# A change to a kernel

A Trainium2 kernel in raw Bass. Each change is traced through the code before it is run; then its result is given, and at the end why.

## The inputs

From the reference program:

~~~python
D_MODEL = 1024
BATCH = 1
SEQ = 256
DEPTH = 2
HEAD_DIM = 64
N_HEADS = D_MODEL // HEAD_DIM
D_MIX = N_HEADS * HEAD_DIM
H_A = N_HEADS // 2
H_B = N_HEADS - H_A
H_C = N_HEADS // 2
H_D = N_HEADS - H_C
D_FF = 256 * ((8 * D_MODEL + 3 * 256 - 1) // (3 * 256))
FFN_RES_WEIGHT = 0.5
Q_BLOCK = 128
MOBA_BLOCK = 256
MOBA_TOPK = 3
MOBA_Q_BLOCK = 64
DILATED_BRANCHES = ((128, 1), (512, 4), (2048, 16))
ROPE_THETA = 10000.0
RMS_EPS = 1e-6
N_EVEN = (DEPTH + 1) // 2
N_ODD = DEPTH // 2
DEPTH_2 = 1
NORM_EPS = 1e-6
PLE_DIM = 256
RW_HEADS = 8
RW_HEAD_DIM = 64
RW_WIDTH = RW_HEADS * RW_HEAD_DIM
RW_DECAY_LORA = 64
RW_ICLR_LORA = 64
RW_GATE_LORA = 128
RW_GN_EPS = 64e-5
RW_COLS = 3 * RW_WIDTH + 2 * RW_DECAY_LORA + 2 * RW_ICLR_LORA + RW_GATE_LORA
MLA_HEADS = 8
MLA_NOPE_DIM = 64
MLA_ROPE_DIM = 32
MLA_V_DIM = 64
MLA_QK_DIM = MLA_NOPE_DIM + MLA_ROPE_DIM
MLA_Q_RANK = 256
MLA_KV_RANK = 128
MLA_COLS = MLA_Q_RANK + MLA_KV_RANK + MLA_ROPE_DIM
N_BRANCHES = 2
def setup_inputs(seed=0):
    out = dict(first_inputs(seed))
    for name, value in second_inputs(seed + 1).items():
        if name != "x":
            out[name + "_2"] = value
    return out
def setup_inputs(seed=0):
    import zlib
    import numpy as np
    out = dict(_drawn_inputs(seed))
    spreads = {}
    factors = {'norm_ffn1': 2.891,
     'g_q_b': 7.936,
     'g_k_b': 8.0,
     'b_f': 3.716,
     'g_q_c': 6.557,
     'g_k_c': 6.888,
     'g_q_d': 8.0,
     'g_k_d': 8.0,
     'norm_ffn2': 3.442,
     'rw_w2_2': 64.0,
     'rw_a0_2': 3.967,
     'rw_k_k_2': 28.072,
     'rw_k_a_2': 8.646,
     'rw_gn_w_2': 26.584,
     'rw_gn_b_2': 64.0,
     'mla_g_qa_2': 8.0,
     'mla_g_kva_2': 5.497,
     'g_ple_2': 63.96,
     'rw_r_k_2': 5.367,
     'g_ffn_2': 8.0,
     'peer_u_2': 2.873}
    for name, (base, spread) in spreads.items():
        noise = np.random.default_rng([zlib.crc32(name.encode()), seed]).standard_normal(out[name].shape)
        drawn = base * np.exp(spread * noise) if base else spread * noise
        out[name] = __import__('jax').numpy.asarray(drawn.astype(out[name].dtype))
    for name, factor in factors.items():
        out[name] = (out[name] * factor).astype(out[name].dtype)
    return out
~~~

## The kernel

This version passes the check below. Parts that the changes do not touch are left out, as marked.

~~~python
from contextlib import ExitStack
import concourse.bass as bass
import numpy as np
from concourse import mybir
F32 = mybir.dt.float32
U32 = mybir.dt.uint32
F32R = mybir.dt.float32r
I32 = mybir.dt.int32
ACT = mybir.ActivationFunctionType
ALU = mybir.AluOpType
AX = mybir.AxisListType
P = 128
T = 256
D = 1024
KC = D // P
HD = 64
DFF = 2816
GROUPS = DFF // 256
# ... lines 19 to 97 left out
    for name, at in VEC.items():
# ... lines 99 to 106 left out
def build(nc, A, out):
    ctx = ExitStack()
    with ctx:
        sb = lambda name, shape, dt=F32: ctx.enter_context(nc.sbuf_tensor(name + "_sb", shape, dt))
        sem = lambda name: ctx.enter_context(nc.semaphore(name))
# ... lines 112 to 116 left out
        RING = 6
        ring = sb("ring", [P, RING, 2048])
# ... lines 119 to 128 left out
        bank = [ctx.enter_context(nc.psum_tensor(f"bank{b}", [P, 512], F32)) for b in range(8)]
        def view(at, *shape, dt=None):
            n = int(np.prod(shape))
            assert at + n <= ARENA
            v = arena[:, at : at + n]
            if dt is not None:
                v = v.bitcast(dt)
            names = "abcde"[: len(shape)]
            if len(shape) == 1:
                return v
            return v.rearrange(f"p ({' '.join(names)}) -> p {' '.join(names)}", **{n_: s for n_, s in zip(names[1:], shape[1:])})
# ... lines 140 to 144 left out
        slot_loaded = [sem(f"slot{i}_loaded") for i in range(RING)]
# ... lines 146 to 149 left out
        full = [sem(f"bank{b}_full") for b in range(8)]
        free = [sem(f"bank{b}_free") for b in range(8)]
        dve_done, act_done, pool_done = sem("dve_done"), sem("act_done"), sem("pool_done")
        named = {}
        def S(name):
            if name not in named:
                named[name] = sem(name)
            return named[name]
        SCALE = {0: 0.125, 1: 0.125, 2: 96.0 ** -0.5}
        fast = lambda name, shape, at_: nc.alloc_sbuf_tensor_at(name + "_sb", shape, F32R, offset=at_)
        hi_ready, split_ready, pair_used = sem("hi_ready"), sem("split_ready"), sem("pair_used")
        xh_ready, hraw_ready, hh_ready = sem("xh_ready"), sem("hraw_ready"), sem("hh_ready")
        xh = fast("xh", [P, KC, T], xn_at)
        xl = fast("xl", [P, KC, T], sq_at)
        PAIR = {("gate", 0): 8192, ("up", 0): 12288, ("gate", 1): 0, ("up", 1): 4096, ("down", 0): 16384, ("down", 1): 16384}
        parts = fast("parts", [P, 26112], arena_at)
        whi = lambda kind, g: parts[:, PAIR[kind, g % 2] : PAIR[kind, g % 2] + 2048]
        wlo = lambda kind, g: parts[:, PAIR[kind, g % 2] + 2048 : PAIR[kind, g % 2] + 4096]
        HH = fast("h_high", [P, 2, T], arena_at + 4 * 20480)
        HL = fast("h_low", [P, 2, T], arena_at + 4 * 20992)
        FFN_SLOTS = 3 * GROUPS
# ... lines 171 to 181 stand in the diff
        def place(kind, g):
            if kind == "down":
                return 3 * g + 4 if g < GROUPS - 1 else FFN_SLOTS - 1
            return (max(3 * g - 1, 0)) + (kind == "up")
        fill_of, fills = {}, [0] * 8
        def plan(label, b):
            fills[b] += 1
            assert label not in fill_of, label
            fill_of[label] = (b, fills[b])
        def fill_begin(pe, label):
            b, n = fill_of[label]
            if n > 1:
                pe.wait_ge(free[b], n - 1)
            return bank[b]
        def fill_end(ins, label):
            ins.then_inc(full[fill_of[label][0]], 1)
        def take(eng, label):
            b, n = fill_of[label]
            eng.wait_ge(full[b], n)
            return bank[b]
        def give(ins, label):
            ins.then_inc(free[fill_of[label][0]], 1)
        def filled(eng, label):
            b, n = fill_of[label]
            eng.wait_ge(full[b], n)
        def emptied(eng, label):
            b, n = fill_of[label]
            eng.wait_ge(free[b], n)
# ... lines 210 to 216 left out
        at = {}
        k = 0
        for l in range(2):
            at["ffn", 2 * l] = k; k += 3 * GROUPS
            at["qkv", l] = k; k += 12
            at["wo", l] = k; k += 4
            at["ffn", 2 * l + 1] = k; k += 3 * GROUPS
        at["in2"] = k; k += 10
        at["mla"] = k; k += 2
        at["gates"] = k; k += 8
        at["br"] = k; k += 4
        at["wo", 2] = k; k += 4
# ... lines 229 to 235 stand in the diff
                return split_ready, before + 1
            return slot_free, k - before + 1
        slot = lambda k, *shape: ring[:, k % RING, 0 : int(np.prod(shape))].rearrange("p (k n) -> p k n", k=shape[0])
        ffn_w = [
            (A["ffn1_w_gate"][0], A["ffn1_w_up"][0], A["ffn1_w_down"][0]),
            (A["ffn2_w_gate"][0], A["ffn2_w_up"][0], A["ffn2_w_down"][0]),
            (A["ffn1_w_gate"][1], A["ffn1_w_up"][1], A["ffn1_w_down"][1]),
            (A["ffn2_w_gate"][1], A["ffn2_w_up"][1], A["ffn2_w_down"][1]),
# ... lines 244 to 246 left out
        rows = lambda w: w.rearrange("(k p) n -> p k n", p=P)
        QK = view(0, 16, T)
        VT = view(4096, 2, 16, HD + 1)
        ROT = view(6176, 512)
# ... lines 251 to 258 stand in the diff
        HSTD = [view(27136 + 512 * j, 512) for j in range(2)]
        WF = view(ARENA - KC * 8, KC, 8)
        FG = view(16448, 4, T)
        FL = view(17472, 8, T)
        FR = view(19520, 8, T)
# ... lines 264 to 269 stand in the diff
                (0, "g_q_c", 0), (2, "g_q_c", 0), (8, "g_k_c", 0), (10, "g_k_c", 0)],
        }
        QK_STEPS = (4, 6, 12, 14, 0, 2, 8, 10)
        PAIRS = {0: (4, 5, 6, 7), 1: (4, 5, 6, 7, 0, 1, 2, 3), 2: (0, 1, 2, 3)}
        def chunks_of(l, s):
# ... lines 275 to 284 left out
        def plan_layer(l):
            for s in range(QKV_SLOTS):
# ... lines 287 to 292 left out
            if l == 1:
                plan(("forget", l), 7)
            if l == 0:
                for t in range(4 + 3):
# ... lines 297 to 300 left out
                    for e in range(2):
                        if 1 <= t <= 4:
                            plan(("pt", l, t - 1, e), e)
                    if 2 <= t < 6:
                        plan(("o", l, t - 2), 7)
                        plan(("ov", l, t - 2), 6)
# ... lines 307 to 315 stand in the diff
                    if t < n:
                        plan(("s", l, t, e), 2 * (t % 2) + e)
                    if 2 <= t < n + 2:
                        plan(("pt", l, t - 2, e), 4 + e)
                if 3 <= t < n + 3:
                    plan(("ov", l, t - 3), 6)
                if t >= 4:
                    plan(("mt", l, t - 4), 7)
# ... lines 324 to 505 left out
        def _(sp):
            def fetch(k, dst, src, i=0, wait=True):
                if wait and k >= RING:
                    who, n = freed(k - RING)
                    sp.wait_ge(who, n + RING * i)
                sp.dma_start(dst, src).then_inc(slot_loaded[k % RING], 16)
            def ffn(f):
                gate, up, down = ffn_w[f]
                def part(kind, g, i=0):
                    k = at["ffn", f] + place(kind, g)
                    n0 = i * 512 + g * 256
                    if kind == "down":
                        fetch(k, slot(k, 2, D), down[bass.ds(n0, 256), :].rearrange("(k p) n -> p k n", p=P), i)
                    else:
                        fetch(k, slot(k, KC, 256), rows(gate if kind == "gate" else up)[:, :, bass.ds(n0, 256)], i)
# ... lines 521 to 533 left out
            def square(k0, w, n):
                for s in range(n):
                    fetch(k0 + s, slot(k0 + s, KC, 256), rows(w)[:, :, s * 256 : (s + 1) * 256])
            sp.wait_ge(loaded_x, 16)
            for l, w_in in ((0, A["w_in_ab"][0]), (1, A["w_in_cd"][0])):
                ffn(2 * l)
# ... lines 540 to 546 stand in the diff
            for s, (a, b) in enumerate(cols):
                k = at["in2"] + s
                fetch(k, slot(k, KC, b - a), rows(w2)[:, :, a:b])
            k = at["mla"]
            fetch(k, slot(k, 2, 768), rows(A["mla_w_qup_2"][0]))
            fetch(k + 1, slot(k + 1, 1, 1024), rows(A["mla_w_kvup_2"][0]))
            for s in range(8):
                k = at["gates"] + s
                fetch(k, slot(k, KC, 256), rows(w2)[:, :, 2336 + 256 * s : 2592 + 256 * s])
            k = at["br"]
            for j, w in enumerate((A["w_br_mla_2"][0], A["w_br_rwkv_2"][0])):
                for s in range(2):
                    fetch(k + 2 * j + s, slot(k + 2 * j + s, 4, 512), rows(w)[:, :, s * 512 : (s + 1) * 512])
            square(at["wo", 2], A["w_out_2"][0], 4)
            square(at["wq"], A["peer_w_q_2"][0], 8)
            k = at["pp"]
            fetch(k, slot(k, 2, 1024), rows(A["w_ple_proj_2"][0]))
            square(at["pg"], A["w_ple_gate_2"][0], 4)
            for m in range(4):
                sp.wait_ge(xn_ready, KC * 9 + 2 * m + 2)
                sp.dma_start(rows(out)[:, 2 * m : 2 * m + 2, :], xn[:, 2 * m : 2 * m + 2, :]).then_inc(S("stored"), 16)
            sp.wait_ge(S("stored"), 4 * 16)
        @block.tensor
        def _(pe):
            owed = [0]
            owed_pairs = [0]
            def mm(dst, lhsT, rhs, start, stop_, loose=False):
                return pe.matmul(dst, lhsT, rhs, start=start, stop=stop_, skip_group_check=loose)
            def mm3(dst, w_hi, w_lo, x_hi, x_lo, start, stop_, loose=False):
                first = mm(dst, w_hi, x_hi, start, False, loose)
                mm(dst, w_lo, x_hi, False, False, loose)
                return first, mm(dst, w_hi, x_lo, False, stop_, loose)
            def release(ins):
                assert not (owed[0] and owed_pairs[0])
                for n, who in ((owed, slot_free), (owed_pairs, pair_used)):
                    if n[0]:
                        ins.then_inc(who, n[0])
                        n[0] = 0
            def have(k, i=0):
                pe.wait_ge(slot_loaded[k % RING], 16 * (k // RING + 1) + 16 * i)
# ... lines 587 to 595 left out
            def ffn(f, n):
                base, base_s = CHUNKS * f, SPLIT0["ffn", f]
                def gate_up(c, i):
# ... lines 599 to 601 left out
                    for j, kind in enumerate(("gate", "up")):
                        if s == 0:
                            pe.wait_ge(split_ready, base_s + place(kind, g) + 1 + 6 * i)
                        hi = whi(kind, g).rearrange("p (k n) -> p k n", k=KC)
                        lo = wlo(kind, g).rearrange("p (k n) -> p k n", k=KC)
                        cols = slice(s * P, (s + 1) * P)
# ... lines 608 to 612 left out
                        if s == 1 and j == 0:
                            ins.then_inc(pair_used, 1)
# ... lines 615 to 617 left out
                def down(c, i):
                    g = c // 2
                    if c % 2 == 0:
                        pe.wait_ge(split_ready, base_s + place("down", g) + 1 + 6 * i)
                    pe.wait_ge(h_ready, base + c + 1 + 4 * i)
                    hi = whi("down", g).rearrange("p (k n) -> p k n", k=2)[:, c % 2, :]
                    lo = wlo("down", g).rearrange("p (k n) -> p k n", k=2)[:, c % 2, :]
                    for m in range(KC):
                        cols = slice(m * P, (m + 1) * P)
                        first, ins = mm3(bank[m // 2][:, (m % 2) * T : (m % 2 + 1) * T], hi[:, cols], lo[:, cols],
# ... lines 628 to 634 left out
                    elif c % 2 == 1:
                        ins.then_inc(pair_used, 1)
# ... lines 637 to 649 left out
            def out_product(l, n_wait, src, order=range(KC)):
                for m in range(KC):
                    k = at["wo", l] + m // 2
                    b = fill_begin(pe, ("y", l, m // 2)) if m % 2 == 0 else bank[fill_of["y", l, m // 2][0]]
                    if m % 2 == 0:
                        have(k)
                    for j, kk in enumerate(order):
                        if m == 0:
                            n_wait(kk)
                        ins = mm(b[:, (m % 2) * T : (m % 2 + 1) * T], slot(k, KC, 256)[:, kk, (m % 2) * P : (m % 2 + 1) * P],
                                 src[:, kk, :], j == 0, j == KC - 1)
                        if j == 0:
                            release(ins)
                    if m % 2:
                        fill_end(ins, ("y", l, m // 2))
                        owed[0] += 1
# ... lines 666 to 672 left out
            def soft_scores(l, i):
                pair = PAIRS[l][i]
                ext = l == 1 and pair < 4
                b = [fill_begin(pe, ("s", l, i, e)) for e in range(2)]
                for a, w, qb in WHOLE if l == 2 else BLOCKS:
                    for e in range(2):
                        h = 2 * pair + e
                        ins = mm(b[e][:, a : a + w], q_of(l, h)[:, qb * P : (qb + 1) * P], k_of(l, h)[:, 0:w], True, not ext)
                        if qb == 1 and not ext:
                            fill_end(ins, ("s", l, i, e))
                    for e in range(2 if ext else 0):
                        h, r = 2 * pair + e, slice(64 * e, 64 * e + 2)
                        ins = mm(b[e][:, a : a + w], FL[r, h, qb * P : (qb + 1) * P], FR[r, h, 0:w], False, True)
                        if qb == 1:
                            fill_end(ins, ("s", l, i, e))
            def soft_turned(l, i):
                both = l == 2
                for e in range(2):
                    b = fill_begin(pe, ("pt", l, i, e))
                    if both:
                        emptied(pe, ("s", l, i, e))
                    else:
                        pe.wait_ge(S("exp_ready"), unit_base[l] + 2 * i + e + 1)
                    pr = (PR2 if both else SM)[(2 * i + e) % 6]
                    moves = ((0, 0), (P, 2 * P), (2 * P, P), (3 * P, 3 * P)) if both else ((0, 0), (P, P), (2 * P, 2 * P))
                    for src, dst in moves:
                        ins = pe.transpose(b[:, dst : dst + P], pr[:, src : src + P], ident)
                    fill_end(ins, ("pt", l, i, e))
            def soft_values(l, i):
                b = fill_begin(pe, ("ov", l, i))
                for e in range(2):
                    emptied(pe, ("pt", l, i, e))
                    h = 2 * PAIRS[l][i] + e
                    ptb = (PT2 if l == 2 else PT)[2 * (i % 2) + e]
                    v = (VM if l == 2 else VT)
                    for qb in range(2):
                        o = b[:, (2 * qb + e) * (HD + 1) : (2 * qb + e + 1) * (HD + 1)]
                        if l == 2:
                            mm(o, ptb[:, qb * P : (qb + 1) * P], v[:, 0, h, :], True, False)
                            ins = mm(o, ptb[:, T + qb * P : T + (qb + 1) * P], v[:, 1, h, :], False, True)
                        else:
                            ins = mm(o, ptb[:, qb * P : (qb + 1) * P], v[:, 0, h, :], True, qb == 0)
                            if qb:
                                ins = mm(o, ptb[:, T : T + P], v[:, 1, h, :], False, True)
                fill_end(ins, ("ov", l, i))
            def soft_mixed(l, i):
                b = fill_begin(pe, ("mt", l, i))
                emptied(pe, ("ov", l, i))
# ... lines 721 to 732 stand in the diff
                    if 3 <= t < n + 3:
                        soft_values(l, t - 3)
                    if t >= 4:
                        soft_mixed(l, t - 4)
            def stick_scores(p):
                b = [fill_begin(pe, ("z", 0, p, e)) for e in range(2)]
                for e in range(2):
                    ins = mm(b[e][:, 0:T], head(QK, 8, 2 * p + e)[:, 0:P], head(QK, 0, 2 * p + e), True, False, loose=True)
                for e in range(2):
                    q, k = head(QK, 0, 2 * p + e), head(QK, 8, 2 * p + e)
                    mm(b[e][:, T : T + P], k[:, P:T], q[:, P:T], False, False, loose=True).then_inc(S("z_ready"), 1)
            def stick_sums(p):
                for e in range(2):
                    b, lg = bank[fill_of["z", 0, p, e][0]], ZL[2 * (p % 2) + e]
                    pe.wait_ge(S("keep_ready"), 2 * (2 * p + e + 1))
                    mm(b[:, 0:T], C("suffix", P), lg[:, 0:T], False, False, loose=True)
                    mm(b[:, P:T], C("after", P), lg[:, T : T + P], False, True, loose=True)
                    fill_end(mm(b[:, T : T + P], C("suffix", P), lg[:, T : T + P], False, True, loose=True), ("z", 0, p, e))
# ... lines 751 to 776 left out
            def layer(l):
                if l == 0:
                    pe.wait_ge(S("masks_loaded"), 16)
                first = 4 * l
                for s in range(QKV_SLOTS):
                    pe.wait_ge(split_ready, SPLIT0["qkv", l] + s + 1)
                    w_hi = qhi(s).rearrange("p (k n) -> p k n", k=KC)
                    w_lo = qlo(s).rearrange("p (k n) -> p k n", k=KC)
                    for half, label in enumerate(chunks_of(l, s)):
                        b = fill_begin(pe, label)
                        cols = slice(half * P, (half + 1) * P)
# ... lines 788 to 800 left out
                    for i in norms_at(l, s):
                        b = fill_begin(pe, ("hssq", l, i))
                        pe.wait_ge(S("hsq_ready"), first + i + 1)
                        ins = mm(b[:, 0:512], C("heads", P), HSQ[i % 2], True, True)
                        fill_end(ins, ("hssq", l, i))
                    for i in turns_at(s):
                        m = qk_pairs[l][i][0]
                        b = fill_begin(pe, ("rot", l, i))
                        pe.wait_ge(S("hn_ready"), first + i + 1)
                        fill_end(mm(b[:, 0:512], C("turn", P), QK[:, m : m + 2, :].rearrange("p a b -> p (a b)"), True, True),
                                 ("rot", l, i))
                if l == 1:
                    b = fill_begin(pe, ("forget", 1))
                    pe.wait_ge(S("wf_loaded"), 16)
                    for kk in range(KC):
                        ins = mm(b[0:8, 0:T], WF[:, kk, :], xh[:, kk, :].bitcast(F32), kk == 0, False)
                        if kk == 0:
                            release(ins)
                        ins = mm(b[0:8, 0:T], WF[:, kk, :], xl[:, kk, :].bitcast(F32), False, kk == KC - 1)
                    fill_end(ins, ("forget", 1))
                for j in (5, 6, 7):
                    emptied(pe, ("v", l, j))
                pe.wait_ge(S("rope_ready"), 4 * (l + 1))
                if l == 0:
                    for m in (9, 10, 11):
                        emptied(pe, ("qk", l, m))
# ... lines 827 to 834 stand in the diff
                    have(k)
                    width = 32 if s == 9 else 256
                    w = slot(k, KC, width)
                    for half in range(1 if s == 9 else 2):
                        m = 2 * s + half
                        b = fill_begin(pe, ("u", m))
                        for kk in range(KC):
# ... lines 842 to 847 left out
                            if kk == 0:
                                release(ins)
                        fill_end(ins, ("u", m))
                    owed[0] += 1
            def gates(first, last):
                for m in range(first, last):
# ... lines 854 to 857 left out
                    for kk in range(KC):
                        ins = mm(b[:, 0:T], slot(k, KC, 256)[:, kk, (m % 2) * P : (m % 2 + 1) * P], xn[:, kk, :], kk == 0, kk == KC - 1)
# ... lines 860 to 908 left out
            def recurrence():
# ... lines 910 to 951 left out
                for w, (d, c) in enumerate(WAVES):
# ... lines 953 to 1010 left out
                    if w < 2:
                        for u in range(4):
                            b = fill_begin(pe, ("ST", w, u))
                            for e in range(2):
                                ps = slice(64 * e, 64 * e + 64)
                                cols = slice(u * P + e * HD, u * P + (e + 1) * HD)
# ... lines 1017 to 1030 left out
            def branches_out():
# ... lines 1032 to 1048 left out
                out_product(2, lambda kk: pe.wait_ge(S("merged"), kk + 1), MG)
# ... lines 1050 to 1159 left out
        def _(act):
            chain = Chain(act_done)
            act.dma_start(xT[:, :, :], rows(A["xT"])).then_inc(loaded_x, 16)
            act.dma_start(con[:, 0:NFIRST], A["con"][:, 0:NFIRST]).then_inc(loaded_c, 16)
            act.dma_start(vec[:, :], A["vec"]).then_inc(loaded_v, 16)
# ... lines 1165 to 1167 left out
            def high(f, kind, g, i=0):
                k = at["ffn", f] + place(kind, g)
                act.wait_ge(slot_loaded[k % RING], 16 * (k // RING + 1) + 16 * i)
                order = 3 * (g - (1 if kind == "down" else 2)) + {"gate": 1, "up": 2, "down": 3}[kind]
                if order > 0 or f == 2:
                    act.wait_ge(pair_used, SPLIT0["ffn", f] + order + 6 * i)
                act.activation(whi(kind, g), ring[:, k % RING, :], ACT.Copy).then_inc(hi_ready, 1)
            def high_qkv(l, s):
                k, base = at["qkv", l] + s, SPLIT0["qkv", l]
                act.wait_ge(slot_loaded[k % RING], 16 * (k // RING + 1))
# ... lines 1178 to 1183 stand in the diff
                    high_qkv(n // 3, 0)
                if f is not None and f > 0:
                    if n in (2, 5):
                        take(act, ("y", n // 3, 0))
                    high(f, "gate", 0)
                    high(f, "up", 0)
                act.preload_act_table(ACT.Sqrt)
                for m in range(4):
                    residual_done(act, n, [m])
                    act.activation(sq[:, 2 * m : 2 * m + 2, :], xT[:, 2 * m : 2 * m + 2, :], ACT.Square).then_inc(sq_ready, 1)
                if n == 0:
                    high(0, "gate", 0)
                src = take(act, ("ssq", n))
                give(act.activation(std[:, :], src[:, 0:T], ACT.Sqrt, bias=eps(0), scale=1.0 / D), ("ssq", n))
                if n <= 5:
                    for k in range(KC):
                        act.wait_ge(S("xraw_ready"), KC * n + k + 1)
                        act.activation(xh[:, k, :], sq[:, k, :], ACT.Copy).then_inc(xh_ready, 1)
            def ffn(f):
# ... lines 1203 to 1207 left out
                if f == 0:
                    act.dma_start(con[:, NFIRST:NCON], A["con"][:, NFIRST:NCON]).then_inc(S("masks_loaded"), 16)
                    act.dma_start(WF, rows(A["w_in_cd"][0])[:, :, 3 * D : 3 * D + 8]).then_inc(S("wf_loaded"), 16)
                    act.dma_start(small[0:8, 40:41], A["b_f"].rearrange("a n -> n a")).then_inc(S("bf_loaded"), 16)
                act.preload_act_table(ACT.Silu)
                def chunk(c, i=0):
                    act.wait_ge(gu_ready, base + c + 1 + 4 * i)
                    act.activation(sgate[:, c % 2, :], bank[4 + c % 2][:, 0:T], ACT.Silu).then_inc(silu_ready, 1)
                    act.wait_ge(hraw_ready, base + c + 1 + 4 * i)
                    act.activation(HH[:, c % 2, :], hT[:, c % 2, :], ACT.Copy).then_inc(hh_ready, 1)
# ... lines 1218 to 1226 left out
            def soft_exp(l, i):
                for e in range(2):
                    j = (2 * i + e) % 6
                    if l == 2:
                        act.wait_ge(S("max_ready"), 2 * i + e + 1)
                        src, dst = take(act, ("s", l, i, e)), PR2[j]
                        act.activation(dst[:, 0:T], src[:, 0:T], ACT.Exp, bias=NM[:, 2 * j : 2 * j + 1], scale=SCALE[l])
                        give(act.activation(dst[:, T : 2 * T], src[:, T : 2 * T], ACT.Exp, bias=NM[:, 2 * j + 1 : 2 * j + 2],
                                            scale=SCALE[l]), ("s", l, i, e))
                    else:
                        emptied(act, ("s", l, i, e))
                        sm = SM[j]
                        act.activation(sm[:, 0:P], sm[:, 0:P], ACT.Exp, bias=NM[:, 2 * j : 2 * j + 1], scale=-1.0)
                        act.activation(sm[:, P:384], sm[:, P:384], ACT.Exp, bias=NM[:, 2 * j + 1 : 2 * j + 2],
                                       scale=-1.0).then_inc(S("exp_ready"), 1)
            def soft_out(l, i):
                w = 512 if l == 2 else 384
                for e in range(2):
                    b = take(act, ("pt", l, i, e))
                    if i >= 2:
                        filled(act, ("ov", l, i - 2))
                    give(act.activation((PT2 if l == 2 else PT)[2 * (i % 2) + e][:, 0:w], b[:, 0:w], ACT.Copy), ("pt", l, i, e))
            def soft(l, n):
                for t in range(n + 2):
                    if t < n:
                        soft_exp(l, t)
                    if t >= 2:
                        soft_out(l, t - 2)
            def stick_keep(p):
                zl = [ZL[2 * (p % 2) + e] for e in range(2)]
                for e in range(2):
                    act.wait_ge(S("z_ready"), 2 * p + e + 1)
                    act.activation(zl[e], bank[fill_of["z", 0, p, e][0]][:, 0:384], ACT.Abs).then_inc(S("abs_ready"), 1)
# ... lines 1260 to 1269 left out
            def layer(l):
# ... lines 1271 to 1275 left out
                first, n = 4 * l, len(qk_pairs[l])
                def roots(i):
                    b = take(act, ("hssq", l, i))
                    if i >= 2:
                        act.wait_ge(S("hn_ready"), first + i - 1)
                    give(act.activation(HSTD[i % 2], b[:, 0:512], ACT.Sqrt, bias=eps(0), scale=1.0 / HD), ("hssq", l, i))
                for s in range(QKV_SLOTS):
                    if s >= 4:
                        for _, _, m in chunks_of(l, s):
                            b = take(act, ("qk", l, m))
                            give(act.activation(QK[:, m, :], b[:, 0:T], ACT.Copy), ("qk", l, m))
                    if s + 3 < QKV_SLOTS:
# ... lines 1288 to 1298 left out
                    roots(7)
                act.preload_act_table_set("natural_log_exp_and_others")
                if l == 1:
                    b = take(act, ("forget", 1))
                    act.wait_ge(S("bf_loaded"), 16)
# ... lines 1304 to 1310 stand in the diff
                            stick_keep(t)
                        if t >= 1:
                            stick_weights(t - 1)
                        if t < 4:
                            soft_exp(0, t)
                        if t >= 1:
                            soft_out(0, t - 1)
            def second_in():
                act.preload_act_table(ACT.Sigmoid)
                residual_done(act, 6)
                act.dma_start(LORA[0], A["rw_w2_2"][0].rearrange("d l n -> (d l) n")).then_inc(S("lora_loaded"), 16)
                act.dma_start(LORA[1], A["rw_a2_2"][0].rearrange("d l n -> (d l) n")).then_inc(S("lora_loaded"), 16)
                act.dma_start(LORA[2], A["rw_g2_2"][0]).then_inc(S("lora_loaded"), 16)
                for m in range(19):
# ... lines 1325 to 1333 left out
                    give(act.activation(dst, b, ACT.Copy), ("u", m))
            def gates(first, last):
# ... lines 1336 to 1358 left out
            def recurrence():
# ... lines 1360 to 1413 left out
                act.dma_start(PIN, rows(A["pT"])).then_inc(S("p_loaded"), 16)
                act.dma_start(KEYS, A["sub_keys_t"].rearrange("h d k -> d h k")).then_inc(S("keys_loaded"), 16)
            def experts():
# ... lines 1417 to 1430 left out
                for u, (tb, h) in enumerate(UNITS):
# ... lines 1432 to 1440 left out
                    for e in range(16):
# ... lines 1442 to 1444 left out
                        act.activation(DG[n % ND], ident, ACT.Copy, scale=WT[:, tb, 16 * h + e : 16 * h + e + 1]).then_inc(S("diag_ready"), 1)
# ... lines 1446 to 1451 left out
                    if h == 7:
                        act.wait_ge(S("v_used"), 128 * (tb + 1))
                        for half in range(2):
                            act.activation(ACC[tb][:, 512 * half : 512 * half + 512], bank[2 * tb + half][:, :],
                                           ACT.Copy).then_inc(S("sums_out"), 1)
# ... lines 1457 to 1461 left out
            for l in range(2):
# ... lines 1463 to 1467 left out
                ffn(2 * l + 1)
# ... lines 1469 to 1478 left out
        def _(dve):
# ... lines 1480 to 1484 left out
            def low(f, kind, g, i=0):
                k = at["ffn", f] + place(kind, g)
                dve.wait_ge(hi_ready, SPLIT0["ffn", f] + place(kind, g) + 1 + 6 * i)
                dve.tensor_tensor(wlo(kind, g), ring[:, k % RING, :], whi(kind, g), ALU.subtract).then_inc(split_ready, 1)
            def low_qkv(l, s):
# ... lines 1490 to 1495 stand in the diff
                if n in (1, 4):
                    low_qkv(n // 3, 0)
                if f is not None:
                    low(f, "gate", 0)
# ... lines 1500 to 1503 left out
                for k in range(KC + (2 if split else 0)):
# ... lines 1505 to 1507 left out
                    if split and k >= 2:
                        dve.wait_ge(xh_ready, KC * n + k - 1)
                        dve.tensor_tensor(xl[:, k - 2, :], sq[:, k - 2, :], xh[:, k - 2, :], ALU.subtract).then_inc(xn_ready, 1)
                if f is not None:
                    low(f, "up", 0)
            def ffn(f):
# ... lines 1514 to 1516 left out
                def chunk(c, i=0):
# ... lines 1518 to 1523 left out
                    dve.tensor_tensor(HL[:, c % 2, :], hT[:, c % 2, :], HH[:, c % 2, :], ALU.subtract).then_inc(h_ready, 1)
# ... lines 1525 to 1543 left out
            def soft_max(l, i):
                for e in range(2):
                    j = (2 * i + e) % 6
                    b = take(dve, ("s", l, i, e))
                    if l == 2:
                        link(dve.tensor_reduce(MX[:, 2 * j : 2 * j + 2], b[:, 0:512].rearrange("p (a b) -> p a b", a=2), AX.X, ALU.max))
                        dve.tensor_scalar(NM[:, 2 * j : 2 * j + 2], MX[:, 2 * j : 2 * j + 2], -SCALE[l], None, ALU.mult)\
                           .then_inc(S("max_ready"), 1)
                        continue
                    if i >= 3:
                        filled(dve, ("pt", l, i - 3, e))
                    mask = C("dilated" if l == 1 and i < 4 else "causal", 384)
                    dve.tensor_tensor_reduce(SM[j][:, 0:P], b[:, 0:P], mask[:, 0:P], -SCALE[l], 3.0e38, ALU.add, ALU.min,
                                             NM[:, 2 * j : 2 * j + 1])
                    give(dve.tensor_tensor_reduce(SM[j][:, P:384], b[:, P:384], mask[:, P:384], -SCALE[l], 3.0e38, ALU.add, ALU.min,
                                                  NM[:, 2 * j + 1 : 2 * j + 2]), ("s", l, i, e))
            def soft_norm(l, i):
                o = take(dve, ("ov", l, i))[:, 0 : 4 * (HD + 1)].rearrange("p (a c) -> p a c", a=4)
                link(dve.reciprocal(RI[i % 2], o[:, :, HD]))
                dst = (MIXM if l == 2 else MIXT)[i % 2].rearrange("p (a c) -> p a c", a=4)
                give(dve.tensor_tensor(dst, o[:, :, 0:HD], RI[i % 2].unsqueeze(2).broadcast_to([P, 4, HD]), ALU.mult), ("ov", l, i))
            def soft_mixed(l, i):
# ... lines 1566 to 1577 stand in the diff
                        soft_mixed(l, t - 4)
            def stick_relu(p):
                for e in range(2):
                    dve.wait_ge(S("abs_ready"), 2 * p + e + 1)
                    link_later = dve.tensor_scalar(ZR[2 * (p % 2) + e], bank[fill_of["z", 0, p, e][0]][:, 0:384], 0.0, 0.125, ALU.max, ALU.mult)
                    link_later.then_inc(S("relu_ready"), 1)
            def stick_sum(p):
                for e in range(2):
# ... lines 1586 to 1588 left out
                    dve.tensor_tensor(ZL[j], ZL[j], ZR[j], ALU.add).then_inc(S("softplus_ready"), 1)
            def stick_out(p):
                b = take(dve, ("o", 0, p))
                give(dve.tensor_copy(MIX[:, p, :], b[:, 0:T]), ("o", 0, p))
            def layer(l):
# ... lines 1594 to 1597 left out
                def normalise(i):
# ... lines 1599 to 1602 left out
                    dve.scalar_tensor_tensor(out=qk, in0=qk, scalar=V(g), in1=HSTD[i % 2], op0=ALU.mult,
                                             op1=ALU.mult).then_inc(S("hn_ready"), 1)
# ... lines 1605 to 1617 left out
                for s in range(QKV_SLOTS):
# ... lines 1619 to 1625 left out
                    if s + 3 < QKV_SLOTS:
# ... lines 1627 to 1631 left out
                def forget():
                    b = take(dve, ("forget", 1))
                    dve.wait_ge(S("bf_loaded"), 16)
                    dve.wait_ge(S("fln_ready"), 1)
                    give(dve.tensor_scalar(FG[0:8, 1, :], b[0:8, 0:T], small[0:8, 40:41], 0.0, ALU.add, ALU.min), ("forget", 1))
                    emptied(dve, ("forget", 1))
                    link(dve.tensor_tensor(FG[0:8, 2, :], FG[0:8, 1, :], FG[0:8, 0, :], ALU.subtract))
                    link(dve.memset(FG[0:8, 1, :], 1.0))
                    link(dve.tensor_tensor_scan(FG[0:8, 3, :], FG[0:8, 1, :], FG[0:8, 2, :], 0.0, ALU.mult, ALU.add))
# ... lines 1641 to 1647 stand in the diff
                            soft_max(0, t)
                            stick_relu(t)
                            stick_sum(t)
                        if 2 <= t < 6:
                            soft_norm(0, t - 2)
                            stick_out(t - 2)
                        if 3 <= t < 7:
                            soft_mixed(0, t - 3)
                residual(("y", l))
            def second_in():
# ... lines 1658 to 1660 left out
                for g in range(3):
                    ms = slice(5 * g, 5 * g + 5)
# ... lines 1663 to 1665 left out
                    link(dve.scalar_tensor_tensor(out=US[:, ms, :], in0=US[:, ms, :], scalar=0.5, in1=U0[:, ms, 1 : T + 1],
                                                  op0=ALU.mult, op1=ALU.subtract))
# ... lines 1668 to 1670 left out
            def latent():
                r = slice(64, 96)
# ... lines 1673 to 1675 left out
                whole, hi, lo = 12582912.0, 6.28125, 0.0019353071795864769
# ... lines 1677 to 1717 left out
            def recurrence():
# ... lines 1719 to 1776 left out
                for w, (d, c) in enumerate(WAVES):
# ... lines 1778 to 1784 left out
                    for l in range(7):
                        for u in range(4):
# ... lines 1787 to 1792 left out
                            else:
                                b = take(dve, ("TT", w, l, u))
                                half = TNTT[u].rearrange("p a e t -> p (a e t)")
                                lo = 0 if l < 6 else 2 * P
# ... lines 1797 to 1844 left out
            def top16(scores, scratch, vals, idx):
                n = len(scores)
                for r in range(2):
                    src = scratch if r else scores
                    lo = slice(8 * r, 8 * r + 8)
# ... lines 1850 to 1956 left out
        def _(pool):
# ... lines 1958 to 1978 left out
            for r in (0, 64):
                pool.dma_start(FL[r : r + 1, :, :], FG[0:8, 0, :]).then_inc(S("forget_ready"), 16)
                pool.dma_start(FR[r + 1 : r + 2, :, :], FG[0:8, 1, :]).then_inc(S("forget_ready"), 16)
            residual_done(pool, 6)
            pool.wait_ge(S("masks_loaded"), 16)
            pool.dma_start(POS[64:96, :], A["positions"].partition_broadcast(32)).then_inc(S("pos_loaded"), 16)
# ... lines 1985 to 2029 left out
    take = lambda name: np.ascontiguousarray(np.asarray(inputs[name]))
# ... lines 2031 to 2051 left out
~~~

## The check

Each version is built for the chip and then run in the instruction-level simulator with its race detector on. The run must end, and the outputs must be finite and agree with the reference within bounds. A version can fail by a data race, a semaphore race, a deadlock, NaN or inf, wrong values, a read of memory that it has not written, or a refusal by the build. The simulator fills memory that was never written with NaN and refuses most reads of bytes that still belong to an earlier tile.

## Change 1, to the kernel above

~~~diff
--- before.py
+++ after.py
@@ -171,11 +171,13 @@
         QKV_SLOTS = 12
         SPLIT0, _split = {}, 0
         for _phase, _count in ((("ffn", 0), FFN_SLOTS), (("qkv", 0), QKV_SLOTS), (("ffn", 1), FFN_SLOTS),
-                               (("ffn", 2), FFN_SLOTS), (("qkv", 1), QKV_SLOTS), (("ffn", 3), FFN_SLOTS)):
+                               (("ffn", 2), FFN_SLOTS), (("qkv", 1), QKV_SLOTS), (("wo", 1), 4), (("ffn", 3), FFN_SLOTS)):
             SPLIT0[_phase] = _split
             _split += _count
         qhi = lambda s: parts[:, (22016, 8192, 12288)[s % 3] :][:, 0:2048]
         qlo = lambda s: parts[:, (24064, 10240, 14336)[s % 3] :][:, 0:2048]
+        ohi = lambda s: parts[:, (21568, 12288)[s % 2] :][:, 0:2048]
+        olo = lambda s: parts[:, (23616, 14336)[s % 2] :][:, 0:2048]
         def splits_after(c):
             g = c // 2
             return [("down", g)] if c % 2 == 0 else [("gate", g + 2), ("up", g + 2)] if g + 2 < GROUPS else []
@@ -229,7 +231,7 @@
         at["wq"] = k; k += 8
         at["pp"] = k; k += 1
         at["pg"] = k; k += 4
-        split_at = [(at[phase], FFN_SLOTS if phase[0] == "ffn" else QKV_SLOTS) for phase in SPLIT0]
+        split_at = [(at[phase], {"ffn": FFN_SLOTS, "qkv": QKV_SLOTS, "wo": 4}[phase[0]]) for phase in SPLIT0]
         def freed(k):
             before = sum(min(max(k - a, 0), n) for a, n in split_at)
             if any(a <= k < a + n for a, n in split_at):
@@ -251,8 +253,8 @@
         MIX = xn
         SM = [view(8224 + 384 * j, 384) for j in range(6)]
         PT = [view(10528 + 384 * j, 384) for j in range(4)]
-        MIXT = [view(12064 + 256 * j, 256) for j in range(2)]
-        ZR = [view(12576 + 384 * j, 384) for j in range(4)]
+        MIXT = [view(6688 + 256 * j, 256) for j in range(2)]
+        ZR = [view(12064 + 384 * j, 384) for j in range(4)]
         ZL = [view(14112 + 384 * j, 384) for j in range(4)]
         ZW = [view(15648 + 384 * j, 384) for j in range(4)]
         HSQ = [view(26112 + 512 * j, 512) for j in range(2)]
@@ -264,6 +266,7 @@
         NM, MX = small[:, 128:140], small[:, 140:152]
         RI = [small[:, 152 + 4 * j : 156 + 4 * j] for j in range(2)]
         unit_base = {0: 0, 1: 8, 2: 24}
+        OUT_SPLITS = (1, 2, 7, 9)
         qk_pairs = {
             0: [(4, "g_q_b", 1), (6, "g_q_b", 1), (12, "g_k_b", 1), (14, "g_k_b", 1)],
             1: [(4, "g_q_d", 1), (6, "g_q_d", 1), (12, "g_k_d", 1), (14, "g_k_d", 1),
@@ -307,9 +310,19 @@
                     if t >= 3:
                         plan(("mt", l, t - 3), 7)
             else:
-                plan_soft(l, 8)
+                for t in range(8 + 4):
+                    for e in range(2):
+                        if t < 8:
+                            plan(("s", l, t, e), e)
+                    for e in range(2):
+                        if 1 <= t <= 8:
+                            plan(("pt", l, t - 1, e), e)
+                    if 2 <= t <= 9:
+                        plan(("ov", l, t - 2), 2)
+                    if 3 <= t <= 10:
+                        plan(("mt", l, t - 3), 3)
             for m in range(4):
-                plan(("y", l, m), m)
+                plan(("y", l, m), m + 4 * l)
         def plan_soft(l, n):
             for t in range(n + 4):
                 for e in range(2):
@@ -540,7 +553,12 @@
                 for s in range(QKV_SLOTS):
                     n0 = 2 * D + 256 * s if s < 4 else QK_STEPS[s - 4] * P
                     fetch(at["qkv", l] + s, slot(at["qkv", l] + s, KC, 256), rows(w_in)[:, :, n0 : n0 + 256])
-                square(at["wo", l], A["w_out"][l], 4)
+                if l == 0:
+                    square(at["wo", l], A["w_out"][l], 4)
+                else:
+                    for j in range(4):
+                        n0 = PAIRS[1][2 * j] * P
+                        fetch(at["wo", l] + j, slot(at["wo", l] + j, 2, D), rows(A["w_out"][l])[:, n0 // P : n0 // P + 2, :])
                 ffn(2 * l + 1)
             w2 = A["w_in_2"][0]
             cols = [(256 * s, 256 * s + 256) for s in range(9)] + [(2304, 2336)]
@@ -721,12 +739,45 @@
                 src = (MIXM if l == 2 else MIXT)[i % 2]
                 pe.transpose(b[:, 0:P], src[:, 0:P], ident)
                 fill_end(pe.transpose(b[:, P:T], src[:, P:T], ident), ("mt", l, i))
+            def out_part(i):
+                j, kk = i // 2, PAIRS[1][i]
+                if i == 0:
+                    for m in range(4):
+                        fill_begin(pe, ("y", 1, m))
+                if i % 2 == 0:
+                    pe.wait_ge(split_ready, SPLIT0["wo", 1] + j + 1)
+                emptied(pe, ("mt", 1, i))
+                hi = ohi(j).rearrange("p (k n) -> p k n", k=2)[:, i % 2, :]
+                lo = olo(j).rearrange("p (k n) -> p k n", k=2)[:, i % 2, :]
+                for m in range(KC):
+                    cols = slice(m * P, (m + 1) * P)
+                    b = bank[fill_of["y", 1, m // 2][0]]
+                    first, ins = mm3(b[:, (m % 2) * T : (m % 2 + 1) * T], hi[:, cols], lo[:, cols], xh[:, kk, :], xl[:, kk, :],
+                                     i == 0 and m % 2 == 0, i == 7, loose=True)
+                    if m == 0:
+                        release(first)
+                    if i == 7 and m % 2:
+                        fill_end(ins, ("y", 1, m // 2))
+                if i % 2:
+                    owed_pairs[0] += 1
+            def soft_and_out():
+                for t in range(8 + 4):
+                    if t == 4:
+                        pe.wait_ge(S("hn_ready"), 12)
+                        pe.wait_ge(S("forget_ready"), 64)
+                    if t < 8:
+                        soft_scores(1, t)
+                    if t >= 4:
+                        out_part(t - 4)
+                    if 1 <= t <= 8:
+                        soft_turned(1, t - 1)
+                    if 2 <= t <= 9:
+                        soft_values(1, t - 2)
+                    if 3 <= t <= 10:
+                        soft_mixed(1, t - 3)
             def soft(l, n):
                 for t in range(n + 4):
                     if t < n:
-                        if l == 1 and t == 4:
-                            pe.wait_ge(S("hn_ready"), 12)
-                            pe.wait_ge(S("forget_ready"), 64)
                         soft_scores(l, t)
                     if 2 <= t < n + 2:
                         soft_turned(l, t - 2)
@@ -827,8 +878,7 @@
                     stick_and_soft()
                     out_product(l, lambda kk: emptied(pe, ("o", 0, kk) if kk < 4 else ("mt", 0, kk - 4)), MIX)
                 else:
-                    soft(1, 8)
-                    out_product(l, lambda kk: emptied(pe, ("mt", 1, (kk + 4) % 8)), MIX, PAIRS[1])
+                    soft_and_out()
             def second_in():
                 for s in range(10):
                     k = at["in2"] + s
@@ -1178,6 +1228,11 @@
                 if s:
                     act.wait_ge(pair_used, base + s - (2 if s > 2 else 3))
                 act.activation(qhi(s), ring[:, k % RING, :], ACT.Copy).then_inc(hi_ready, 1)
+            def high_out(j):
+                k = at["wo", 1] + j
+                act.wait_ge(slot_loaded[k % RING], 16 * (k // RING + 1))
+                act.wait_ge(pair_used, SPLIT0["qkv", 1] + 10 + 2 * j if j < 2 else SPLIT0["wo", 1] + j - 1)
+                act.activation(ohi(j), ring[:, k % RING, :], ACT.Copy).then_inc(hi_ready, 1)
             def norm(n):
                 f = {0: 0, 2: 1, 3: 2, 5: 3}.get(n)
                 if n in (1, 4):
@@ -1304,7 +1359,16 @@
                     chain.link(act, act.activation(FG[0:8, 0, :], b[0:8, 0:T], ACT.Abs, bias=small[0:8, 40:41]))
                     chain.link(act, act.activation(FG[0:8, 0, :], FG[0:8, 0, :], ACT.Exp, scale=-1.0))
                     act.activation(FG[0:8, 0, :], FG[0:8, 0, :], ACT.Ln, bias=C("one", 1)[0:8, :]).then_inc(S("fln_ready"), 1)
-                    soft(1, 8)
+                    for t in range(8 + 3):
+                        if t < 8:
+                            soft_exp(1, t)
+                        if 1 <= t <= 8:
+                            soft_out(1, t - 1)
+                        if t in OUT_SPLITS:
+                            high_out(OUT_SPLITS.index(t))
+                        if t >= 3:
+                            b = take(act, ("mt", 1, t - 3))
+                            act.activation(xh[:, PAIRS[1][t - 3], :], b[:, 0:T], ACT.Copy).then_inc(S("mixh_ready"), 1)
                 else:
                     for t in range(4 + 1):
                         if t < 4:
@@ -1490,6 +1554,10 @@
                 k = at["qkv", l] + s
                 dve.wait_ge(hi_ready, SPLIT0["qkv", l] + s + 1)
                 dve.tensor_tensor(qlo(s), ring[:, k % RING, :], qhi(s), ALU.subtract).then_inc(split_ready, 1)
+            def low_out(j):
+                k = at["wo", 1] + j
+                dve.wait_ge(hi_ready, SPLIT0["wo", 1] + j + 1)
+                dve.tensor_tensor(olo(j), ring[:, k % RING, :], ohi(j), ALU.subtract).then_inc(split_ready, 1)
             def norm(n):
                 name, c0 = norm_g[n]
                 f = {0: 0, 2: 1, 3: 2, 5: 3}.get(n)
@@ -1566,12 +1634,10 @@
                 b = take(dve, ("mt", l, i))
                 dst = YM if l == 2 else MIX
                 give(dve.tensor_copy(dst[:, PAIRS[l][i], :], b[:, 0:T]), ("mt", l, i))
-            def soft(l, n, after_first=lambda: None):
+            def soft(l, n):
                 for t in range(n + 5):
                     if t < n:
                         soft_max(l, t)
-                        if t == 0:
-                            after_first()
                     if 3 <= t < n + 3:
                         soft_norm(l, t - 3)
                     if 4 <= t < n + 4:
@@ -1641,7 +1707,20 @@
                     dve.tensor_scalar(FG[0:8, 0, :], FG[0:8, 3, :], 8.0, None, ALU.mult).then_inc(S("sums_ready"), 1)
                     dve.tensor_scalar(FG[0:8, 1, :], FG[0:8, 3, :], -8.0, None, ALU.mult).then_inc(S("sums_ready"), 1)
                 if l == 1:
-                    soft(1, 8, forget)
+                    for t in range(8 + 3):
+                        if t < 8:
+                            soft_max(1, t)
+                        if t == 0:
+                            forget()
+                        if 2 <= t <= 9:
+                            soft_norm(1, t - 2)
+                        if t in OUT_SPLITS:
+                            low_out(OUT_SPLITS.index(t))
+                        if t >= 3:
+                            b = take(dve, ("mt", 1, t - 3))
+                            dve.wait_ge(S("mixh_ready"), t - 2)
+                            kk = PAIRS[1][t - 3]
+                            give(dve.tensor_tensor(xl[:, kk, :], b[:, 0:T], xh[:, kk, :], ALU.subtract), ("mt", 1, t - 3))
                 else:
                     for t in range(4 + 4):
                         if t < 4:
~~~

### Trace

1. Hunks in order.
- SPLIT0 gains ("wo",1) with 4 entries. New `ohi`/`olo` views of `parts`: 21568/23616 for even s, 12288/14336 for odd s.
- `split_at` covers the wo phase, so `freed` changes.
- `MIXT` moves to 6688 and `ZR` to 12064. `OUT_SPLITS` is (1,2,7,9).
- Layer 1 bank plan: s and pt on banks 0/1, ov on 2, mt on 3, y on 4..7.
- SP loads layer 1's w_out by row pairs.
- PE gets `out_part` and `soft_and_out`; `soft` loses its l == 1 waits; `out_product` goes for layer 1.
- ACT gets `high_out` and a new loop writing `xh` (`mixh_ready`).
- DVE gets `low_out` and a new loop writing `xl`.

2. Arena ranges.
- VT is 4096..6176, ROT 6176..6688, MIXT now 6688..7200, and SM starts at 8224. No printed view overlaps MIXT.
- PT ends at 12064, where ZR (to 13600) begins; ZL begins at 14112.
- ohi(0) is 21568..23616, just after FR's end (19520+2048=21568). olo(0) ends at 25664, below HSQ at 26112.
- ohi(1) is 12288..14336 and olo(1) 14336..16384, below FG at 16448. ZR, ZL and ZW overlap these but belong to layer 0.

3. Does `high_out` overwrite qkv operands still being read? qkv slot 9 sits at 22016..26112 and slot 11 at 12288..16384. j=0 waits `pair_used` for SPLIT0["qkv",1]+10, which covers slot 9; j=1 waits for +12, which covers slot 11. The last owed pair is released in the forget product, before the loop. j=2 waits for wo+1 and j=3 for wo+2, matching `owed_pairs[0] += 1` after i=1 and i=3, released by the first matmul group of i=2 and i=4. These waits close the incoming side.

4. Ring accounting. For wo slots, `fetch` of a later k waits on `split_ready` through `freed`. DVE's `low_out(j)` waits `hi_ready` at SPLIT0["wo",1]+j+1, reads the slot and increments `split_ready`. Both splits read the slot before that increment. The loads are `slot(...,2,D)`, 2048 elements, the same size ACT reads. Pair j has rows PAIRS[1][2j] and the next: 4,5 / 6,7 / 0,1 / 2,3, so chunk kk matches `i % 2`.

5. Deadlock? At PE t=0, scores fill banks 0/1; DVE `soft_max` empties them; ACT takes exp. At t=1, s(1) needs s(0) emptied, then pt(0) needs s(1) emptied and `exp_ready`. At t=2, s(2) needs pt(0) emptied, which ACT does at its t=1. At t=6, `out_part(2)` releases wo+1, which ACT wants in `high_out(2)` at t=7; `out_part(4)` needs it at t=8. `high_out(3)` at ACT t=9 wants wo+2, released by `out_part(4)` at PE t=8, and `out_part(6)` comes at t=10. mt(t-3) at DVE t needs ov(t-3) emptied at DVE t-1. No cycle appears.

6. Mixed halves. ACT writes `xh[:, kk]` after taking mt and increments `mixh_ready`; DVE waits for t-2, subtracts into `xl`, and gives the bank. PE waits `emptied(("mt",1,i))` before reading both. ACT and DVE both read bank 3, but DVE's read is behind `mixh_ready`, so there is no bank collision. The last of the earlier `xh`/`xl` readers are the qkv and forget matmuls, earlier on PE.

7. PSUM groups in `out_part`: start only for i == 0 and even m, so each bank's bits are cleared once. The odd half then finds clear bits and overwrites, as the Trainium skill's PSUM page states for a matmul without `first_mm`. Sums stay open in banks 4..7 while other work uses 0..3.

8. What happens after the last parts? Out_part(7) uses j=3, so its operands are ohi(3)=12288..14336 and olo(3)=14336..16384, second halves: 13312..14336 and 15360..16384. The loop signals ("y",1,0) at m=1, by `if i == 7 and m % 2: fill_end(ins, ("y", 1, m // 2))`. Matmuls for m=2..7 still follow, reading columns 256..1023 of those halves.

9. Who writes there next? ACT's `norm(5)` has f=3 and runs `take(act, ("y", n // 3, 0))`, then `high(f, "gate", 0)` and `high(f, "up", 0)`. PAIR["up",0] is 12288, so whi("up",0) is 12288..14336. Gate 0 is at 8192..12288, clear of the out operands; up 0 lies exactly on ohi(3).

10. Does `high` itself wait for out_part(7)? For up, g=0, order = 3*(0-2)+2 = -4, and f=3 is not 2, so `if order > 0 or f == 2` skips the `pair_used` wait. The other wait is `slot_loaded` for k = at["ffn",3]+1. Its DMA waits on freed(k-6), and k-6 = at["ffn",3]-5 is qkv slot 11, the wo slots being -4..-1. That is a split made long before out_part(7), so it gives no ordering.

11. Could program order on ACT close it? The last ACT item in `layer(1)` takes mt(1,7), which precedes out_part(7). The y(1,0) take orders only matmuls up to m=1. `residual_done` comes after both `high` calls in `norm`. In the old code this take sufficed because `out_product` read its weights from `ring`, not from `parts`. Now ACT's write of 13312..14336 is unordered with PE's reads for m=2..7: 18 matmuls of width 256. The last pair's `pair_used` increment is only owed, released later, and ACT does not wait for it.

12. The DVE side: `low(f,"up",0)` comes after norm work behind the residual, whose y banks are full only after m=7. That half is closed; only ACT's high half is exposed. Even where the gate 0 copy delays ACT on a given schedule, no semaphore gives an order, so a race detector has a pair to report.

13. Forecast. Deadlock, plan and space checks close. The exposed pair is ACT's up-0 write over ohi(3) against out_part(7)'s later matmuls. It is present on every schedule as an unordered access, so a data race is the expected first failure.

Verdict before the run: it fails with a data race (chance of passing: 6 in 100).

### Result

The version failed with a data race.

~~~text
RaceCondition: Single-core race (core 0)
WRITE(parts_sb_51) without proper synchronization with prior op READ(parts_sb_51) which is PE instruction #6509, but this WRITE is only synchronized with PE instructions through #6506.
Prior Instruction I-4997 :  PE Matmult out=[dt.float32@bank5_set:[[512, 128], [1, 256]]] in=[dt.float32r@xl_sb_50_set+768:[[2048, 128], [1, 256]], dt.float32r@parts_sb_51_set+13568:[[26112, 128], [1, 128]]] start_tensor_calc=False stop_tensor_calc=True tile_size=(128, 128) tile_position=(0, 0) 
Current Instruction I-10535 : ACT Activation wait:S[slot0_loaded]>=368 out=[dt.float32r@parts_sb_51_set+12288:[[26112, 128], [1, 2048]]] in=[dt.float32@ring_sb_set:[[12288, 128], [1, 2048]], 0, 1, 0] func=ActivationFunctionType.Copy  update:S[hi_ready]++1
~~~

## Trying a fix

Steps 8 to 11 found this fault. Column 13568 is 12288+1024+256: out_part(7)'s m=2 high half, with bank5 as output. #6509 ends that m, and #6506 ends m=1, the last matmul covered by the ("y",1,0) take before ACT's write.

~~~diff
--- before.py
+++ after.py
@@ -1242,4 +1242,6 @@
                         take(act, ("y", n // 3, 0))
                     high(f, "gate", 0)
+                    if n == 5:
+                        take(act, ("y", 1, 3))
                     high(f, "up", 0)
                 act.preload_act_table(ACT.Sqrt)
~~~

The ("y",1,3) fill comes from the last matmul of out_part(7), so it covers every read of ohi(3). It also precedes the Square writes to `sq`, which share `sq_at` with `xl` and would otherwise race on chunk 3. PE needs nothing from ACT's norm(5) to finish out_part(7), so no cycle appears. No counts or space change. Left-out residual and release code, and the numerical result, are the remaining risks. Chance of passing: 87 in 100.

The patched version passed the check.

The run confirms that ACT's up-0 copy now has order behind `out_part(7)`; the patched version was not run on a chip. The patch cures the fault. It gives up only the overlap of that copy, and of ACT's later work, with the last matmuls; the gate-0 copy keeps its place. The forecast's race on chunk 3 rests on left-out lines, the allocation of `sq` and `residual_done`, and no run tested it.

## Why change 1 failed

The rule comes from the check's message: a write must be ordered behind every earlier read of its bytes, and a fill signal orders only the matmuls up to the one that carries it. The Trainium skill's TensorE page says matmuls complete in program order, so a fill signalled by the final matmul covers all the reads. Before the change `out_product` read its weights from `ring`, so its matmuls read none of the bytes that this copy writes. A chip could compute wrong sums on a late PE; not run.

The trace in hindsight. The real cause was reached. Steps 8 to 11 decided it: the y(1,0) signal at m=1, `PAIR["up", 0]` equal to the start of `ohi(3)`, and no other ordering wait.
Step 11 is false in its count: "ACT's write of 13312..14336 is unordered with PE's reads for m=2..7: 18 matmuls". Eighteen matmuls remain, but only the 12 using `hi` read that range; the 6 using `lo` read `olo(3)`.
Step 2 is loose in one sentence, "No printed view overlaps MIXT": `wlo("up", 1)` is `parts` 6144 to 8192 and covers MIXT at 6688 to 7200, though in the FFN phases and not in attention.
Step 12's "only ACT's high half is exposed" leaves out ACT's Square writes to `sq`, which likely shares bytes with `xl`; the patched version's wait stands before them too.
Step 3's account of the last owed pair rests partly on left-out qkv lines, and step 12's on left-out DVE lines. The patched version, which keeps these hunks, shows no failure from the doubts on deadlock and arena overlap.

To carry over. When a product's weights move from the ring into a shared scratch region, check that the next writer of those bytes is ordered behind the last matmul that reads them. A wait on the first output bank covers only the matmuls up to that bank's signal.
